# A change to a kernel

A Trainium2 kernel in Tile for eight cores. Each change is traced through the code before it is run; then its result is given, and at the end why.

## The inputs

From the reference program:

~~~python
D_MODEL = 1024
BATCH = 1
SEQ = 256
DEPTH = 1
RG_WIDTH = D_MODEL
RG_BLOCKS = 8
RG_CONV = 4
RG_C = 8.0
SG_WIDTH = D_MODEL
SG_GROUPS = 8
SG_CHUNK = 128
ATT_HEADS = 8
HEAD_DIM = D_MODEL // ATT_HEADS
ATT_WIDTH = ATT_HEADS * HEAD_DIM
MOBA_BLOCK = 256
MOBA_TOPK = 3
Q_CHUNK = 16
D_FF = 3 * D_MODEL
FFN_CONV = 3
LN_EPS = 1e-5
DEEPNORM_ALPHA = (2 * DEPTH) ** 0.25
DEEPNORM_BETA = (8 * DEPTH) ** -0.25
NEG = -1e30
IN_WIDTHS = (RG_WIDTH, RG_WIDTH, SG_WIDTH, SG_WIDTH, ATT_WIDTH, ATT_WIDTH, ATT_WIDTH,
             D_MODEL, D_MODEL, D_MODEL)
D_IN = sum(IN_WIDTHS)
IN_SPLITS = tuple(sum(IN_WIDTHS[:i]) for i in range(1, len(IN_WIDTHS)))
kernel_name = "hybrid_rglru_gmlp_moba_deepnorm"
_first_inputs = setup_float32
_narrow_inputs = setup_float32
~~~

The reference program's inputs, by name, type and shape, before any split over the cores:

~~~text
x: bfloat16 [1, 256, 1024]
w_in: bfloat16 [1, 1024, 10240]
conv_rg_w: bfloat16 [1, 4, 1024]
conv_rg_b: bfloat16 [1, 1024]
w_rgate: bfloat16 [1, 8, 128, 128]
b_rgate: bfloat16 [1, 1024]
w_igate: bfloat16 [1, 8, 128, 128]
b_igate: bfloat16 [1, 1024]
lru_lambda: bfloat16 [1, 1024]
sgu_ln_g: bfloat16 [1, 1024]
sgu_ln_b: bfloat16 [1, 1024]
w_spatial: bfloat16 [1, 8, 128, 128]
b_spatial: bfloat16 [1, 8, 128]
w_out: bfloat16 [1, 1024, 1024]
ln_mix_g: bfloat16 [1, 1024]
ln_mix_b: bfloat16 [1, 1024]
w_ffn_up: bfloat16 [1, 1024, 6144]
conv_ffn_w: bfloat16 [1, 3, 3072]
conv_ffn_b: bfloat16 [1, 3072]
w_ffn_down: bfloat16 [1, 3072, 1024]
ln_ffn_g: bfloat16 [1, 1024]
ln_ffn_b: bfloat16 [1, 1024]
~~~

## The kernel

This version passes the check below.

~~~python
from concourse import bass, mybir
F32 = mybir.dt.float32
BF = mybir.dt.bfloat16
ACT = mybir.ActivationFunctionType
OP = mybir.AluOpType
GROUPS = [list(range(8))]
ALPHA = 2.0 ** 0.25
EPS = 1e-5
SCALE = 128.0 ** -0.5
NEG = -1e30
SV, Q, K, AX, V, SU, AG, GA, GS, GM = 3, 4, 5, 0, 6, 2, 1, 7, 8, 9
LOAD_ORDER = (SV, AX, Q, K, V, SU, AG, GA, GS, GM)
def input_shard_spec():
    ax = ("core_a", "core_b", "hbm")
    return {
        "w_rgate": (None, ax, None, None),
        "w_igate": (None, ax, None, None),
        "w_spatial": (None, ax, None, None),
        "b_spatial": (None, ax, None),
        "conv_rg_w": (None, None, ax),
        "conv_rg_b": (None, ax),
        "b_rgate": (None, ax),
        "b_igate": (None, ax),
        "lru_lambda": (None, ax),
        "sgu_ln_g": (None, ax),
        "sgu_ln_b": (None, ax),
        "w_out": (None, None, ax),
        "conv_ffn_w": (None, None, ax),
        "conv_ffn_b": (None, ax),
        "w_ffn_down": (None, ax, None),
    }
def kernel(tc, ins, outs):
    nc = tc.nc
    E = mybir.EngineType
    with (
        tc.sbuf_pool(name="sb", bufs=1) as sb,
        tc.psum_pool(name="pp", bufs=1) as pp,
    ):
        def P(n, shape=(128, 512), dt=F32):
            return pp.tile(list(shape), dt, name=f"P{n}", tag=f"P{n}")
        def S(name, shape, dt=BF):
            return sb.tile(list(shape), dt, name=name, tag=name)
        stat_all = S("stat_all", [128, 8, 12], F32)
        mer_all = [S(f"mer_all{i}", [128, 8, 128]) for i in range(2)]
        z_all = [S("z_all0", [128, 8, 130]), S("z_all1", [128, 8, 128])]
        zst_all = [S(f"zst_all{i}", [128, 8, 2], F32) for i in range(2)]
        rc = [S(f"rc{i}", [128, 1024]) for i in range(2)]
        fin_all = [S(f"fin_all{i}", [64, 8, 256]) for i in range(2)]
        with tc.collective(
            replica_groups=GROUPS,
            shared_outs=[t[:] for t in (stat_all, *mer_all, *zst_all, *rc, *fin_all)]
            + [t[:, :, 0:128] for t in z_all],
            sems=9,
        ) as cc:
            with tc.manual_schedule(engines={E.PE, E.Activation, E.DVE, E.Pool, E.SP}):
                body(tc, nc, ins, outs, cc, cc.sems, P, S, stat_all, mer_all, z_all, zst_all, rc, fin_all)
def body(tc, nc, ins, outs, cc, sem, P, S, stat_all, mer_all, z_all, zst_all, rc, fin_all):
    ins = {k: v[:] for k, v in ins.items()}
    ve, sc, gp, pe, sy = nc.vector, nc.scalar, nc.gpsimd, nc.tensor, nc.sync
    AXX = mybir.AxisListType.X
    def bcast(dst, src, s, pat, kind="repeat"):
        return cc.remote_dma_broadcast_einops(dst, src, remote_sem=s, **{kind: pat})
    x_sb = S("x_sb", [128, 2, 1024])
    xin = ins["x"][0].rearrange("(i p) c -> p i c", p=128)
    sy.dma_start(out=x_sb[:, 0], in_=xin[:, 0])
    sc.dma_start(out=x_sb[:, 1], in_=xin[:, 1])
    pid_s = sy.partition_id()
    win = ins["w_in"][0].rearrange("(k p) (g c) -> p k g c", p=128, g=10)
    w = {g: S(f"w{g}", [128, 8, 128]) for g in LOAD_ORDER}
    def after(inst, *earlier):
        for e in earlier:
            tc.add_manual_dep(inst.ins, e.ins.name, mybir.DependencyInfo(
                mybir.DependencyClass.Sync, mybir.DependencyReason.DATA), reason="load order")
    def load_w(g, *earlier):
        after(sy.dma_start(out=w[g][:], in_=win[:, :, g, bass.ds(pid_s * 128, 128)]), *earlier)
    vecA = S("vecA", [5, 128])
    vecB = S("vecB", [3, 128])
    vec2 = S("vec2", [30, 128])
    wri = S("wri", [128, 2, 128])
    sc.dma_start(out=vecA[4:5], in_=ins["lru_lambda"])
    sc.dma_start(out=vecA[0:4], in_=ins["conv_rg_w"][0])
    for g in LOAD_ORDER[:3]:
        load_w(g)
    wsrc = S("wsrc", [128, 512])
    ve.memset(wsrc[:], 0.0)
    ident = S("ident", [128, 128])
    ve.memset(ident[:], 1.0)
    gp.affine_select(out=ident[:], in_=ident[:], pattern=[[-1, 128]], compare_op=OP.is_equal,
                     fill=0.0, base=0, channel_multiplier=1)
    gp.dma_start(out=vecB[0:1, :], in_=ins["conv_rg_b"])
    gp.dma_start(out=vecB[1:2, :], in_=ins["b_rgate"])
    gp.dma_start(out=vecB[2:3, :], in_=ins["b_igate"])
    gp.dma_start(out=wri[:, 0], in_=ins["w_rgate"][0, 0])
    gp.dma_start(out=wri[:, 1], in_=ins["w_igate"][0, 0])
    cmask = S("cmask", [128, 128])
    ve.memset(cmask[:], 0.0)
    gp.affine_select(out=cmask[:], in_=cmask[:], pattern=[[-1, 128]], compare_op=OP.is_ge,
                     fill=NEG, base=0, channel_multiplier=1)
    triu = S("triu", [128, 128])
    ve.memset(triu[:], 1.0)
    gp.affine_select(out=triu[:], in_=triu[:], pattern=[[1, 128]], compare_op=OP.is_ge,
                     fill=0.0, base=0, channel_multiplier=-1)
    wsp = S("wsp", [128, 128])
    gp.dma_start(out=wsp[:], in_=ins["w_spatial"][0, 0])
    bs_row = S("bs_row", [1, 128])
    gp.dma_start(out=bs_row[:], in_=ins["b_spatial"][0])
    gp.dma_start(out=vec2[28:29, :], in_=ins["sgu_ln_g"])
    gp.dma_start(out=vec2[29:30, :], in_=ins["sgu_ln_b"])
    gp.dma_start(out=vec2[0:9, :], in_=ins["conv_ffn_w"][0].rearrange("t (m c) -> (t m) c", c=128))
    gp.dma_start(out=vec2[9:12, :], in_=ins["conv_ffn_b"].rearrange("o (m c) -> (o m) c", c=128))
    gp.dma_start(out=vec2[12:20, :], in_=ins["ln_mix_g"].rearrange("o (m c) -> (o m) c", c=128))
    gp.dma_start(out=vec2[20:28, :], in_=ins["ln_mix_b"].rearrange("o (m c) -> (o m) c", c=128))
    scr = S("scr", [128, 1], F32)
    one = S("one", [128, 1], F32)
    ve.memset(one[:], 0.5)
    def table(f):
        sc.activation(scr[:], one[:], f)
    table(ACT.Softplus)
    warm_ps = P(7)
    def warm(n):
        for _ in range(n):
            pe.matmul(warm_ps[:], wsrc[:, 0:128], wsrc[:], start=True, stop=True)
    warm(6)
    ones_r = S("ones_r", [1, 128])
    ve.memset(ones_r[:], 1.0)
    ones_m = S("ones_m", [128, 128])
    ve.memset(ones_m[:], 1.0)
    mhalf = S("mhalf", [128, 1], F32)
    ve.memset(mhalf[:], -0.5)
    xpad = S("xpad", [128, 259])
    ve.memset(xpad[:, 0:3], 0.0)
    hpad = S("hpad", [128, 3, 258])
    ve.memset(hpad[:, :, 0:2], 0.0)
    sel = S("sel", [128, 4, 16, 4])
    ve.memset(sel[:], 0.0)
    zop = [S(f"zop{i}", [128, 8, 16, 4]) for i in range(2)]
    for i in range(2):
        ve.memset(zop[i][:], 0.0)
    inv = S("inv", [128, 1])
    ve.memset(inv[:], 1.0 / 1024)
    epsc = S("epsc", [128, 1], F32)
    ve.memset(epsc[:], EPS)
    pid_v = ve.partition_id()
    identf = S("identf", [128, 128], F32)
    ve.tensor_copy(identf[:], ident[:])
    s16 = S("s16", [128, 16])
    with nc.allow_low_precision("exact 0/1 sums"):
        ve.tensor_reduce(s16[:], ident[:].rearrange("p (r t) -> p t r", t=16), AXX, OP.add)
    for q in range(4):
        ve.tensor_copy(sel[:, q, :, q], s16[:])
    b16 = S("b16", [64, 16], F32)
    ve.tensor_reduce(b16[:], ident[0:64, 0:64].rearrange("p (t q) -> p t q", q=4), AXX, OP.add)
    blk = S("blk", [64, 16, 4], F32)
    ve.tensor_scalar(blk[:], b16[:].unsqueeze(2).broadcast_to([64, 16, 4]), 1.0 / 1024, None, OP.mult)
    selo = S("selo", [128, 16, 4], F32)
    ve.tensor_copy(selo[:], identf[:, bass.ds(pid_v * 16, 16)].unsqueeze(2).broadcast_to([128, 16, 4]))
    xT = S("xT", [128, 8, 256])
    for i in range(2):
        tp = P(i, [128, 8, 128], BF)
        for k in range(8):
            pe.transpose(tp[:, k], x_sb[:, i, k * 128:(k + 1) * 128], ident[:])
        xt_done = ve.tensor_copy(xT[:, 0:4, i * 128:(i + 1) * 128], tp[:, 0:4])
        sc.copy(xT[:, 4:8, i * 128:(i + 1) * 128], tp[:, 4:8])
    load_w(LOAD_ORDER[3], xt_done)
    load_w(LOAD_ORDER[4])
    row4 = S("row4", [4, 4, 256])
    for n, nm in enumerate(("ln_mix_g", "ln_mix_b", "ln_ffn_g", "ln_ffn_b")):
        sy.dma_start(out=row4[:, n], in_=ins[nm].rearrange("o (q c) -> (o q) c", q=4))
    vA = P(2, [128, 6], BF)
    pe.transpose(vA[:, 0:5], vecA[:], ident[0:5, 0:5])
    vca = S("vca", [128, 5], F32)
    ve.tensor_copy(vca[:], vA[:, 0:5])
    sp = S("sp", [128, 1], F32)
    sc.activation(sp[:], vca[:, 4:5], ACT.Softplus, scale=-1.0)
    table(ACT.Gelu_apprx_tanh)
    sp4 = S("sp4", [128, 2], F32)
    ve.tensor_scalar(sp4[:, 0:1], sp[:], 4.0, None, OP.mult)
    ve.tensor_scalar(sp4[:, 1:2], sp[:], -4.0, None, OP.mult)
    dg = S("dg", [128, 4, 128])
    for k in range(4):
        ve.tensor_scalar(dg[:, k], ident[:], vca[:, k:k + 1], None, OP.mult)
    def proj(g, bank):
        ps = P(bank, [128, 256])
        for k in range(8):
            pe.matmul(ps[:], w[g][:, k], xT[:, k], start=(k == 0), stop=(k == 7))
        return ps
    def proj_tok(g, bank):
        ps = P(bank, [128, 2, 128])
        for i in range(2):
            for k in range(8):
                pe.matmul(ps[:, i], xT[:, k, i * 128:(i + 1) * 128], w[g][:, k], start=(k == 0), stop=(k == 7))
        return ps
    svps = proj_tok(SV, 6)
    sv = S("sv", [128, 2, 128], F32)
    sc.activation(sv[:], svps[:], ACT.Gelu_apprx_tanh)
    table(ACT.Exp)
    stat = S("stat", [128, 12], F32)
    for i in range(2):
        st_done = ve.bn_stats(stat[:, i * 6:(i + 1) * 6], sv[:, i])
    for g in LOAD_ORDER[5:]:
        load_w(g, *((st_done,) if g == LOAD_ORDER[5] else ()))
    inc = bcast(stat_all[:], stat[:], sem[0], "R p f -> S p R f")
    cc.wait_inc(sem[0], inc, acquire=[stat_all[:]])
    warm(2)
    ps = proj(AX, 4)
    ve.tensor_copy(xpad[:, 3:259], ps[:])
    vB = P(2, [128, 4], BF)
    pe.transpose(vB[:, 0:3], vecB[:], ident[0:3, 0:3])
    warm(1)
    cps = P(5, [128, 256])
    for k in range(4):
        pe.matmul(cps[:], dg[:, k], xpad[:, k:k + 256], start=(k == 0), stop=(k == 3))
    vcb = S("vcb", [128, 3], F32)
    ve.tensor_copy(vcb[:], vB[:, 0:3])
    xc = S("xc", [128, 256])
    ve.tensor_scalar(xc[:], cps[:], vcb[:, 0:1], None, OP.add)
    hb = S("hb", [128, 2], F32)
    ve.tensor_scalar(hb[:], vcb[:, 1:3], 0.5, None, OP.mult)
    ps = proj(Q, 0)
    qT = S("qT", [128, 256])
    sc.mul(qT[:], ps[:], SCALE)
    rg = P(6, [128, 2, 256])
    for j in range(2):
        pe.matmul(rg[:, j], wri[:, j], xc[:], start=True, stop=True)
    th = S("th", [128, 2, 256], F32)
    for j in range(2):
        sc.activation(th[:, j], rg[:, j], ACT.Tanh, bias=hb[:, j:j + 1], scale=0.5)
    a_t = S("a_t", [128, 256], F32)
    sc.activation(a_t[:], th[:, 0], ACT.Exp, bias=sp4[:, 1:2], scale=sp4[:, 1:2])
    tz = S("tz", [128, 256], F32)
    sc.activation(tz[:], th[:, 0], ACT.Tanh, bias=sp4[:, 0:1], scale=sp4[:, 0:1])
    wps = P(2, [128, 128], BF)
    pe.transpose(wps[:], wsp[:], ident[:])
    wT = S("wT", [128, 128])
    ve.tensor_mul(wT[:], wps[:], triu[:])
    ax_own = S("ax_own", [128, 256], F32)
    ve.tensor_scalar(ax_own[:].unsqueeze(1), xT[:, bass.ds(pid_v, 1), :], ALPHA, None, OP.mult)
    ps = proj(K, 1)
    kT = S("kT", [128, 256])
    ve.tensor_copy(kT[:], ps[:])
    ix = S("ix", [128, 256], F32)
    ve.scalar_tensor_tensor(ix[:], th[:, 1], 1.0, xc[:], OP.add, OP.mult)
    rps = P(3, [128, 2, 128])
    pe.matmul(rps[:, 0], ones_m[:], wT[:], start=True, stop=True)
    pe.matmul(rps[:, 1], ones_r[:], bs_row[:], start=True, stop=True)
    lgs = []
    for i in range(2):
        n = 128 * (i + 1)
        lg = P((2, 4)[i], [128, 256])
        pe.matmul(lg[:, n - 128:n], ident[:], cmask[:], start=True, stop=False, skip_group_check=True)
        lgs.append(lg)
    for i in range(2):
        n = 128 * (i + 1)
        if i:
            pe.matmul(lgs[i][:, 0:128], qT[:, 128:256], kT[:, 0:128], start=False, stop=False, skip_group_check=True)
        pe.matmul(lgs[i][:, n - 128:n], qT[:, i * 128:(i + 1) * 128], kT[:, n - 128:n], start=False, stop=True,
                  skip_group_check=True)
    nmax = S("nmax", [128, 2], F32)
    rsum = S("rsum", [128, 2], F32)
    rinv = S("rinv", [128, 2], F32)
    p = [S(f"p{i}", [128, 128 * (i + 1)]) for i in range(2)]
    pn = [S(f"pn{i}", [128, 128 * (i + 1)]) for i in range(2)]
    asq = S("asq", [128, 256], F32)
    om = S("om", [128, 256], F32)
    for i in range(2):
        n = 128 * (i + 1)
        ve.tensor_reduce(nmax[:, i:i + 1], lgs[i][:, 0:n], AXX, OP.max, negate=True)
        if i == 0:
            ve.tensor_mul(asq[:], a_t[:], a_t[:])
        else:
            ve.scalar_tensor_tensor(om[:], asq[:], 1.0, tz[:], OP.add, OP.mult)
        sc.activation(p[i][:], lgs[i][:, 0:n], ACT.Exp, bias=nmax[:, i:i + 1], accum_out=rsum[:, i:i + 1])
    sq = S("sq", [128, 256], F32)
    table(ACT.Sqrt)
    sc.activation(sq[:], om[:], ACT.Sqrt)
    table(ACT.Gelu_apprx_tanh)
    mv = S("mv", [128, 2, 2], F32)
    sview = stat_all[:].rearrange("p r (i s) -> p i r s", i=2)
    for i in range(2):
        ve.bn_aggr(mv[:, i], sview[:, i])
    ve.tensor_scalar(mv[:, :, 1], mv[:, :, 1], EPS, None, OP.add)
    rs = S("rs", [128, 2], F32)
    gp.tensor_tensor(rs[:], mv[:, :, 1], mhalf[:].broadcast_to([128, 2]), OP.pow)
    for i in range(2):
        ve.reciprocal(rinv[:, i:i + 1], rsum[:, i:i + 1])
        ve.tensor_scalar(pn[i][:], p[i][:], rinv[:, i:i + 1], None, OP.mult)
    ps = proj_tok(V, 5)
    v_sb = S("v_sb", [128, 2, 128])
    ve.tensor_copy(v_sb[:], ps[:])
    supS = proj(SU, 0)
    su = S("su", [128, 256])
    sc.activation(su[:], supS[:], ACT.Gelu_apprx_tanh)
    tps = P(1, [128, 3, 128], BF)
    pT = S("pT", [128, 3, 128])
    for blkno, (i, j) in enumerate(((0, 0), (1, 0), (1, 1))):
        pe.transpose(tps[:, blkno], pn[i][:, j * 128:(j + 1) * 128], ident[:])
    ve.tensor_copy(pT[:], tps[:])
    vn = S("vn", [128, 2, 128])
    for i in range(2):
        ve.tensor_scalar(vn[:, i], sv[:, i], mv[:, i, 0:1], rs[:, i:i + 1], OP.subtract, OP.mult)
    u_t = S("u_t", [128, 256], F32)
    ve.tensor_mul(u_t[:], sq[:], ix[:])
    h_t = S("h_t", [128, 256], F32)
    ve.tensor_tensor_scan(h_t[:], a_t[:], u_t[:], 0.0, OP.mult, OP.add)
    vps2 = P(4, [128, 30], BF)
    pe.transpose(vps2[:], vec2[:], ident[0:30, 0:30])
    vc2 = S("vc2", [128, 30], F32)
    ve.tensor_copy(vc2[:], vps2[:])
    agps = proj(AG, 5)
    ga = S("ga", [128, 256])
    sc.activation(ga[:], agps[:], ACT.Gelu_apprx_tanh)
    rsb = S("rsb", [128, 128], F32)
    bsb = S("bsb", [128, 128], F32)
    ve.tensor_copy(bsb[:], rps[:, 1])
    ve.scalar_tensor_tensor(rsb[:], rps[:, 0], vc2[:, 29:30], bsb[:], OP.mult, OP.add)
    yps = P(2, [128, 256])
    pe.matmul(yps[:, 0:128], v_sb[:, 0], pT[:, 0], start=True, stop=True)
    pe.matmul(yps[:, 128:256], v_sb[:, 0], pT[:, 1], start=True, stop=False)
    pe.matmul(yps[:, 128:256], v_sb[:, 1], pT[:, 2], start=False, stop=True)
    sps = P(6, [128, 256])
    for i in range(2):
        pe.matmul(sps[:, i * 128:(i + 1) * 128], vn[:, i], wT[:], start=True, stop=True)
    ym = S("ym", [128, 256])
    ve.tensor_copy(ym[:], yps[:])
    ys = S("ys", [128, 2, 128])
    for i in range(2):
        ve.scalar_tensor_tensor(ys[:, i], sps[:, i * 128:(i + 1) * 128], vc2[:, 28:29], rsb[:], OP.mult, OP.add)
    ys2 = S("ys2", [128, 256])
    ve.tensor_mul(ys2[:], ys[:].rearrange("p i c -> p (i c)"), su[:])
    ya = S("ya", [128, 256])
    ve.scalar_tensor_tensor(ya[:], h_t[:], 0.5, ga[:], OP.mult, OP.mult)
    gaps = proj(GA, 1)
    tgA = S("tgA", [128, 256])
    sc.activation(tgA[:], gaps[:], ACT.Tanh, scale=0.5)
    mA = S("mA", [128, 256])
    ve.scalar_tensor_tensor(mA[:], tgA[:], 1.0, ya[:], OP.add, OP.mult)
    gsps = proj(GS, 2)
    tgS = S("tgS", [128, 256])
    sc.activation(tgS[:], gsps[:], ACT.Tanh, scale=0.5)
    mS = S("mS", [128, 256])
    ve.scalar_tensor_tensor(mS[:], tgS[:], 1.0, ys2[:], OP.add, OP.mult)
    m01 = S("m01", [128, 256])
    ve.tensor_add(m01[:], mA[:], mS[:])
    half = lambda t, i: t[:, i * 128:(i + 1) * 128]
    tgM = S("tgM", [128, 256])
    mM = S("mM", [128, 256])
    mer = S("mer", [128, 256])
    incs = []
    for i in range(2):
        gmps = P((0, 3)[i], [128, 128])
        for k in range(8):
            pe.matmul(gmps[:], w[GM][:, k], xT[:, k, i * 128:(i + 1) * 128], start=(k == 0), stop=(k == 7))
        sc.activation(half(tgM, i), gmps[:], ACT.Tanh, scale=0.5)
        ve.scalar_tensor_tensor(half(mM, i), half(tgM, i), 1.0, half(ym, i), OP.add, OP.mult)
        mer_done = ve.tensor_add(half(mer, i), half(m01, i), half(mM, i))
        incs.append(bcast(mer_all[i][:], half(mer, i), sem[1 + i], "R p f -> S p R f"))
    for i in range(2):
        cc.wait_inc(sem[1 + i], incs[i], acquire=[mer_all[i][:]])
    wo = S("wo", [128, 8, 128])
    sy.dma_start(out=wo[:], in_=ins["w_out"][0].rearrange("(k p) c -> p k c", p=128))
    wup = S("wup", [128, 2, 8, 384])
    wupd = ins["w_ffn_up"][0].rearrange("(k p) (g c) -> p g k c", p=128, g=2)
    def load_up(g, k, *earlier):
        after(sy.dma_start(out=wup[:, g, k:k + 2], in_=wupd[:, g, k:k + 2, bass.ds(pid_s * 384, 384)]), *earlier)
    for k in (0, 2, 4):
        load_up(0, k)
    load_up(0, 6, mer_done)
    dgf = S("dgf", [128, 9, 128])
    for k in range(9):
        sc.activation(dgf[:, k], ident[:], ACT.Copy, scale=vc2[:, k:k + 1])
    ve.tensor_copy(z_all[0][:, :, 128], vc2[:, 12:20])
    ve.tensor_copy(z_all[0][:, :, 129], vc2[:, 20:28])
    g_own = S("g_own", [128, 2], F32)
    ve.tensor_copy(g_own[:, 0:1], vc2[:, bass.ds(pid_v + 12, 1)])
    ve.tensor_scalar(g_own[:, 1:2], g_own[:, 0:1], 0.5, None, OP.mult)
    axg = S("axg", [128, 256], F32)
    ve.tensor_scalar(axg[:], ax_own[:], g_own[:, 0:1], None, OP.mult)
    oneh = S("oneh", [4, 16, 4])
    ve.tensor_copy(oneh[:], ident[0:4, 0:4].unsqueeze(1).broadcast_to([4, 16, 4]))
    rows = {}
    for n in range(2):
        rps4 = P(5 + n, [64, 2, 256])
        pe.matmul(rps4[:], oneh[:].rearrange("p t q -> p (t q)"), row4[:, 2 * n:2 * n + 2], start=True, stop=True)
        for j, nm in enumerate((("ln_mix_g", "ln_mix_b"), ("ln_ffn_g", "ln_ffn_b"))[n]):
            rows[nm] = S("row_" + nm, [64, 256], F32)
            sc.mul(rows[nm][:], rps4[:, j], ALPHA if nm == "ln_mix_b" else 1.0)
    warm(3)
    mps = [P(i, [128, 128]) for i in range(2)]
    for i in range(2):
        for k in range(8):
            pe.matmul(mps[i][:], wo[:, k], mer_all[i][:, k], start=(k == 0), stop=(k == 7))
    z = S("z", [128, 256])
    gz = S("gz", [128, 256])
    zsq = S("zsq", [128, 256])
    zst = S("zst", [128, 2, 2], F32)
    incs = [0, 0]
    for i in range(2):
        z_done = ve.scalar_tensor_tensor(half(gz, i), mps[i][:], g_own[:, 1:2], half(axg, i), OP.mult, OP.add)
        incs[i] += bcast(z_all[i][:, :, 0:128], half(gz, i), sem[3 + i], "R p f -> S p R f")
        ve.scalar_tensor_tensor(half(z, i), mps[i][:], 0.5, half(ax_own, i), OP.mult, OP.add)
        ve.tensor_mul(half(zsq, i), half(z, i), half(z, i))
    for i in range(2):
        zps = P(2 + i, [128, 2])
        for j, t in enumerate((z, zsq)):
            pe.matmul(zps[:, j:j + 1], half(t, i), inv[:], start=True, stop=True)
        ve.tensor_copy(zst[:, i], zps[:])
        incs[i] += bcast(zst_all[i][:], zst[:, i], sem[3 + i], "R p f -> S p R f")
    warm(3)
    load_up(1, 0, z_done)
    load_up(1, 2)
    load_up(1, 4)
    load_up(1, 6)
    wd = S("wd", [128, 3, 1024])
    sy.dma_start(out=wd[:], in_=ins["w_ffn_down"][0].rearrange("(k p) c -> p k c", p=128))
    for i in range(2):
        cc.wait_inc(sem[3 + i], incs[i], acquire=[z_all[i][:, :, 0:128], zst_all[i][:]])
    cols = (130, 128)
    G = [P(2 * i, [128, 3, cols[i]]) for i in range(2)]
    U = [None] * 2
    fold = [S(f"fold{g}", [2, 3, 128]) for g in range(2)]
    def up(g, i, mis=range(3)):
        if g and mis[0] == 0:
            U[i] = P(2 * i + 1, [128, 3, cols[i]])
        for mi in mis:
            for k in range(8):
                pe.matmul((G, U)[g][i][:, mi], wup[:, g, k, mi * 128:(mi + 1) * 128], z_all[i][:, k],
                          start=(mi == 0 and k == 0), stop=False, skip_group_check=True)
    sbc = [S(f"sbc{g}", [128, 3, 2]) for g in range(2)]
    def rows_a(g):
        ve.tensor_copy(sbc[g][:], (G, U)[g][0][:, :, 128:130])
    def rows_b(g):
        rp = P(5 + g, [2, 3, 128], BF)
        for mi in range(3):
            pe.transpose(rp[:, mi], sbc[g][:, mi], ident[:])
        sc.copy(fold[g][:], rp[:])
    mr = S("mr", [2, 2, 128])
    rstd = S("rstd", [128, 2, 128], F32)
    def close(g, i):
        for mi in range(3):
            pe.matmul((G, U)[g][i][:, mi, 0:128], fold[g][:, mi], mr[:, i], start=False, stop=True,
                      skip_group_check=True)
    sm = S("sm", [128, 2, 2], F32)
    nr = S("nr", [128, 2, 2], F32)
    var = S("var", [128, 2, 1], F32)
    cm = S("cm", [128, 2, 2])
    cr = S("cr", [128, 2, 128], F32)
    def stats_a(i):
        ve.tensor_reduce(sm[:, i], zst_all[i][:].rearrange("p r s -> p s r"), AXX, OP.add)
        ve.tensor_scalar(nr[:, i, 0:1], sm[:, i, 0:1], -1.0, None, OP.mult)
        ve.tensor_scalar(sm[:, i, 1:2], sm[:, i, 1:2], EPS, None, OP.add)
        ve.scalar_tensor_tensor(var[:, i], sm[:, i, 0:1], nr[:, i, 0:1], sm[:, i, 1:2], OP.mult, OP.add)
        gp.tensor_tensor(nr[:, i, 1:2], var[:, i], mhalf[:], OP.pow)
    def own(i):
        for q in range(4):
            ve.tensor_copy(zop[i][:, 2 * q:2 * q + 2, :, q], z_all[i][:, 2 * q:2 * q + 2, bass.ds(pid_v * 16, 16)])
    def stats_b(i):
        ve.tensor_copy(cr[:, i], nr[:, i, 1:2].broadcast_to([128, 128]))
        ve.tensor_copy(cm[:, i, 0:1], nr[:, i, 0:1])
        ve.tensor_mul(cm[:, i, 1:2], var[:, i], nr[:, i, 1:2])
    def stats_c(i):
        bp = P(7, [128, 128])
        pe.matmul(bp[:], cr[:, i], identf[:], start=True, stop=True)
        bm = P(4, [2, 128])
        pe.matmul(bm[:], cm[:, i], ident[:], start=True, stop=True)
        ve.tensor_copy(rstd[:, i], bp[:])
        sc.copy(mr[:, i], bm[:])
    zT = [None] * 2
    osp = [None] * 2
    def own_rows(i):
        zT[i] = P((5, 7)[i], [64, 256])
        for k in range(8):
            pe.matmul(zT[i][:, (k % 2) * 128:(k % 2 + 1) * 128], zop[i][:, k].rearrange("p t q -> p (t q)"), ident[:],
                      start=(k == 0), stop=(k >= 6), skip_group_check=True)
        osp[i] = P(6, [64, 2])
        pe.matmul(osp[i][:], selo[:].rearrange("p t q -> p (t q)"), nr[:, i], start=True, stop=True)
    act = S("act", [128, 3, 2, 128])
    ge = S("ge", [128, 2, 3, 128])
    ur = S("ur", [128, 2, 3, 128])
    rb = lambda i: rstd[:, i].unsqueeze(1).broadcast_to([128, 3, 128])
    def pad(i):
        ve.tensor_mul(hpad[:, :, 2 + i * 128:130 + i * 128], G[i][:, :, 0:128], rb(i))
    def conv(i):
        cps = P(4, [128, 3, 128])
        for mi in range(3):
            for t in range(3):
                pe.matmul(cps[:, mi], dgf[:, t * 3 + mi], hpad[:, mi, t + i * 128:t + i * 128 + 128],
                          start=(t == 0), stop=(t == 2))
        for mi in range(3):
            sc.activation(ge[:, i, mi], cps[:, mi], ACT.Gelu_apprx_tanh, bias=vc2[:, 9 + mi:10 + mi])
    def scale_u(i):
        ve.tensor_mul(ur[:, i], U[i][:, :, 0:128], rb(i))
    def mul_up(i):
        for mi in range(3):
            ve.tensor_mul(act[:, mi, i], ge[:, i, mi], ur[:, i, mi])
    up(0, 0)
    stats_a(0)
    stats_a(1)
    rows_a(0)
    stats_b(0)
    own(0)
    up(0, 1, (0,))
    rows_b(0)
    up(0, 1, (1,))
    stats_c(0)
    stats_b(1)
    own(1)
    up(0, 1, (2,))
    close(0, 0)
    pad(0)
    stats_c(1)
    up(1, 0, (0,))
    close(0, 1)
    conv(0)
    pad(1)
    up(1, 0, (1, 2))
    rows_a(1)
    conv(1)
    rows_b(1)
    up(1, 1, (0, 1))
    close(1, 0)
    scale_u(0)
    up(1, 1, (2,))
    mul_up(0)
    close(1, 1)
    scale_u(1)
    mul_up(1)
    part = [S(f"part{i}", [128, 1024]) for i in range(2)]
    yos = [S(f"yo{i}", [64, 256]) for i in range(2)]
    for i in range(2):
        dps = [P(2 * i + h) for h in range(2)]
        for mi in range(3):
            for h in range(2):
                pe.matmul(dps[h][:], act[:, mi, i], wd[:, mi, h * 512:(h + 1) * 512], start=(mi == 0), stop=(mi == 2))
        ve.tensor_copy(part[i][:, 0:512], dps[0][:])
        sc.copy(part[i][:, 512:1024], dps[1][:])
        own_rows(i)
        ost = S(f"ost{i}", [64, 2], F32)
        ve.tensor_copy(ost[:, 0:1], osp[i][:, 0:1])
        ve.tensor_scalar(ost[:, 1:2], osp[i][:, 1:2], ALPHA, None, OP.mult)
        yt = S(f"yt{i}", [64, 256], F32)
        ve.scalar_tensor_tensor(yt[:], rows["ln_mix_g"][:], ost[:, 0:1], zT[i][:], OP.mult, OP.add)
        ve.scalar_tensor_tensor(yos[i][:], yt[:], ost[:, 1:2], rows["ln_mix_b"][:], OP.mult, OP.add)
        incs[i] = bcast(rc[i][:], part[i][:], sem[5 + i], "R (S t) c -> S (R t) c", kind="rearrange")
    finc = [0, 0]
    fin = [S(f"fin{i}", [64, 256]) for i in range(2)]
    od = outs[0][0].rearrange("(i r t) (q c) -> i (t q) r c", i=2, r=8, q=4)
    fos, mes, r2s, m2s = [None] * 2, [None] * 2, [None] * 2, [None] * 2
    def norm_a(i):
        cc.wait_inc(sem[5 + i], incs[i], acquire=[rc[i][:]])
        fo = fos[i] = P((4, 5)[i], [64, 256])
        pe.matmul(fo[:], ident[0:64, 0:64], yos[i][:], start=True, stop=False, skip_group_check=True)
        for q in range(4):
            pe.matmul(fo[:], sel[:, q].rearrange("p t q -> p (t q)"), rc[i][:, q * 256:(q + 1) * 256],
                      start=False, stop=(q == 3), skip_group_check=True)
        me = mes[i] = S(f"me{i}", [64, 2], F32)
        fsq = S(f"fsq{i}", [64, 256])
        sc.activation(fsq[:], fo[:], ACT.Square, accum_out=me[:, 1:2])
        ve.tensor_reduce(me[:, 0:1], fo[:], AXX, OP.add)
    def norm_b(i):
        sps2 = P((6, 7)[i], [64, 2])
        pe.matmul(sps2[:], blk[:].rearrange("p t q -> p (t q)"), mes[i][:], start=True, stop=True)
        m2 = m2s[i] = S(f"m2{i}", [64, 2], F32)
        ve.tensor_copy(m2[:], sps2[:])
        v2 = S(f"v2{i}", [64, 2], F32)
        ve.tensor_mul(v2[:, 0:1], m2[:, 0:1], m2[:, 0:1])
        ve.scalar_tensor_tensor(v2[:, 1:2], m2[:, 1:2], EPS, v2[:, 0:1], OP.add, OP.subtract)
        r2 = r2s[i] = S(f"r2{i}", [64, 1], F32)
        gp.tensor_tensor(r2[:], v2[:, 1:2], mhalf[0:64], OP.pow)
    n2 = [S(f"n2{i}", [64, 256], F32) for i in range(2)]
    def norm_c(i):
        ve.scalar_tensor_tensor(n2[i][:], fos[i][:], m2s[i][:, 0:1], rows["ln_ffn_g"][:], OP.subtract, OP.mult)
    def norm_d(i):
        ve.scalar_tensor_tensor(fin[i][:], n2[i][:], r2s[i][:], rows["ln_ffn_b"][:], OP.mult, OP.add)
        finc[i] = bcast(fin_all[i][:], fin[i][:], sem[7 + i], "R p f -> S p R f")
    norm_a(0)
    norm_b(0)
    norm_c(0)
    norm_a(1)
    norm_d(0)
    norm_b(1)
    norm_c(1)
    norm_d(1)
    for i in range(2):
        cc.wait_inc(sem[7 + i], finc[i], acquire=[fin_all[i][:]])
        (sy if i == 0 else sc).dma_start(out=od[i], in_=fin_all[i][:])
~~~

## The check

Each version is built for the chip and then run in the instruction-level simulator with its race detector on. The run must end, and the outputs must be finite and agree with the reference within bounds. A version can fail by a data race, a semaphore race, a deadlock, NaN or inf, wrong values, a read of memory that it has not written, or a refusal by the build. The simulator fills memory that was never written with NaN and refuses most reads of bytes that still belong to an earlier tile. Tile gives a tile its slot at its first write; tiles of one tag take their slots in the order in which the code first writes them, while other ready work may be reordered; a deadlock over slots is found when the kernel is built. The race detector takes semaphore waits and drains, with what follows from them, as order. Queue order serves between TensorE's matmuls and transposes, except in the row-tile case below; on another engine it does not order a compute instruction's write after an earlier compute instruction's read, whatever the distance. It also counts as data races, when nothing orders them, two engines on one PSUM bank and 32-partition quadrant, reads included; two matmuls from different row tiles of one tiling mode into one bank and quadrant; and two Pool instructions in which different Q7 cores both read or both write the same 16 partitions, the cores being counted from each operand's start partition. A wait on an engine's compute instruction covers its earlier compute instructions. Most reads of SBUF or PSUM bytes last written under another tensor's name are refused, padding included.

## Change 1, to the kernel above

~~~diff
--- before.py
+++ after.py
@@ -50,7 +50,7 @@
             replica_groups=GROUPS,
             shared_outs=[t[:] for t in (stat_all, *mer_all, *zst_all, *rc, *fin_all)]
             + [t[:, :, 0:128] for t in z_all],
-            sems=9,
+            sems=11,
         ) as cc:
             with tc.manual_schedule(engines={E.PE, E.Activation, E.DVE, E.Pool, E.SP}):
                 body(tc, nc, ins, outs, cc, cc.sems, P, S, stat_all, mer_all, z_all, zst_all, rc, fin_all)
@@ -116,10 +116,10 @@
     def table(f):
         sc.activation(scr[:], one[:], f)
     table(ACT.Softplus)
-    warm_ps = P(7)
-    def warm(n):
+    def warm(n, bank=7):
+        ps = P(bank)
         for _ in range(n):
-            pe.matmul(warm_ps[:], wsrc[:, 0:128], wsrc[:], start=True, stop=True)
+            pe.matmul(ps[:], wsrc[:, 0:128], wsrc[:], start=True, stop=True)
     warm(6)
     ones_r = S("ones_r", [1, 128])
     ve.memset(ones_r[:], 1.0)
@@ -322,18 +322,20 @@
         pe.matmul(sps[:, i * 128:(i + 1) * 128], vn[:, i], wT[:], start=True, stop=True)
     ym = S("ym", [128, 256])
     ve.tensor_copy(ym[:], yps[:])
+    ya = S("ya", [128, 256])
+    ve.scalar_tensor_tensor(ya[:], h_t[:], 0.5, ga[:], OP.mult, OP.mult)
     ys = S("ys", [128, 2, 128])
     for i in range(2):
         ve.scalar_tensor_tensor(ys[:, i], sps[:, i * 128:(i + 1) * 128], vc2[:, 28:29], rsb[:], OP.mult, OP.add)
     ys2 = S("ys2", [128, 256])
     ve.tensor_mul(ys2[:], ys[:].rearrange("p i c -> p (i c)"), su[:])
-    ya = S("ya", [128, 256])
-    ve.scalar_tensor_tensor(ya[:], h_t[:], 0.5, ga[:], OP.mult, OP.mult)
     gaps = proj(GA, 1)
     tgA = S("tgA", [128, 256])
     sc.activation(tgA[:], gaps[:], ACT.Tanh, scale=0.5)
     mA = S("mA", [128, 256])
     ve.scalar_tensor_tensor(mA[:], tgA[:], 1.0, ya[:], OP.add, OP.mult)
+    oneh = S("oneh", [4, 16, 4])
+    ve.tensor_copy(oneh[:], ident[0:4, 0:4].unsqueeze(1).broadcast_to([4, 16, 4]))
     gsps = proj(GS, 2)
     tgS = S("tgS", [128, 256])
     sc.activation(tgS[:], gsps[:], ACT.Tanh, scale=0.5)
@@ -356,6 +358,13 @@
         incs.append(bcast(mer_all[i][:], half(mer, i), sem[1 + i], "R p f -> S p R f"))
     for i in range(2):
         cc.wait_inc(sem[1 + i], incs[i], acquire=[mer_all[i][:]])
+    rows = {}
+    for n in range(2):
+        rps4 = P(5 + n, [64, 2, 256])
+        pe.matmul(rps4[:], oneh[:].rearrange("p t q -> p (t q)"), row4[:, 2 * n:2 * n + 2], start=True, stop=True)
+        for j, nm in enumerate((("ln_mix_g", "ln_mix_b"), ("ln_ffn_g", "ln_ffn_b"))[n]):
+            rows[nm] = S("row_" + nm, [64, 256], F32)
+            sc.mul(rows[nm][:], rps4[:, j], ALPHA if nm == "ln_mix_b" else 1.0)
     wo = S("wo", [128, 8, 128])
     sy.dma_start(out=wo[:], in_=ins["w_out"][0].rearrange("(k p) c -> p k c", p=128))
     wup = S("wup", [128, 2, 8, 384])
@@ -375,16 +384,7 @@
     ve.tensor_scalar(g_own[:, 1:2], g_own[:, 0:1], 0.5, None, OP.mult)
     axg = S("axg", [128, 256], F32)
     ve.tensor_scalar(axg[:], ax_own[:], g_own[:, 0:1], None, OP.mult)
-    oneh = S("oneh", [4, 16, 4])
-    ve.tensor_copy(oneh[:], ident[0:4, 0:4].unsqueeze(1).broadcast_to([4, 16, 4]))
-    rows = {}
-    for n in range(2):
-        rps4 = P(5 + n, [64, 2, 256])
-        pe.matmul(rps4[:], oneh[:].rearrange("p t q -> p (t q)"), row4[:, 2 * n:2 * n + 2], start=True, stop=True)
-        for j, nm in enumerate((("ln_mix_g", "ln_mix_b"), ("ln_ffn_g", "ln_ffn_b"))[n]):
-            rows[nm] = S("row_" + nm, [64, 256], F32)
-            sc.mul(rows[nm][:], rps4[:, j], ALPHA if nm == "ln_mix_b" else 1.0)
-    warm(3)
+    warm(5)
     mps = [P(i, [128, 128]) for i in range(2)]
     for i in range(2):
         for k in range(8):
@@ -393,18 +393,21 @@
     gz = S("gz", [128, 256])
     zsq = S("zsq", [128, 256])
     zst = S("zst", [128, 2, 2], F32)
+    incz = [0, 0]
     incs = [0, 0]
     for i in range(2):
         z_done = ve.scalar_tensor_tensor(half(gz, i), mps[i][:], g_own[:, 1:2], half(axg, i), OP.mult, OP.add)
-        incs[i] += bcast(z_all[i][:, :, 0:128], half(gz, i), sem[3 + i], "R p f -> S p R f")
+        incz[i] = bcast(z_all[i][:, :, 0:128], half(gz, i), sem[3 + i], "R p f -> S p R f")
         ve.scalar_tensor_tensor(half(z, i), mps[i][:], 0.5, half(ax_own, i), OP.mult, OP.add)
-        ve.tensor_mul(half(zsq, i), half(z, i), half(z, i))
-    for i in range(2):
+        sc.activation(half(zsq, i), half(z, i), ACT.Square)
         zps = P(2 + i, [128, 2])
         for j, t in enumerate((z, zsq)):
             pe.matmul(zps[:, j:j + 1], half(t, i), inv[:], start=True, stop=True)
-        ve.tensor_copy(zst[:, i], zps[:])
-        incs[i] += bcast(zst_all[i][:], zst[:, i], sem[3 + i], "R p f -> S p R f")
+        sc.copy(zst[:, i], zps[:])
+        if i == 0:
+            table(ACT.Sqrt)
+    for i in range(2):
+        incs[i] = bcast(zst_all[i][:], zst[:, i], sem[9 + i], "R p f -> S p R f")
     warm(3)
     load_up(1, 0, z_done)
     load_up(1, 2)
@@ -412,8 +415,10 @@
     load_up(1, 6)
     wd = S("wd", [128, 3, 1024])
     sy.dma_start(out=wd[:], in_=ins["w_ffn_down"][0].rearrange("(k p) c -> p k c", p=128))
-    for i in range(2):
-        cc.wait_inc(sem[3 + i], incs[i], acquire=[z_all[i][:, :, 0:128], zst_all[i][:]])
+    cc.wait_inc(sem[3], incz[0], acquire=[z_all[0][:, :, 0:128]])
+    cc.wait_inc(sem[9], incs[0], acquire=[zst_all[0][:]])
+    cc.wait_inc(sem[4], incz[1], acquire=[z_all[1][:]])
+    cc.wait_inc(sem[10], incs[1], acquire=[zst_all[1][:]])
     cols = (130, 128)
     G = [P(2 * i, [128, 3, cols[i]]) for i in range(2)]
     U = [None] * 2
@@ -442,21 +447,24 @@
     sm = S("sm", [128, 2, 2], F32)
     nr = S("nr", [128, 2, 2], F32)
     var = S("var", [128, 2, 1], F32)
+    sd = S("sd", [128, 2, 1], F32)
     cm = S("cm", [128, 2, 2])
     cr = S("cr", [128, 2, 128], F32)
     def stats_a(i):
         ve.tensor_reduce(sm[:, i], zst_all[i][:].rearrange("p r s -> p s r"), AXX, OP.add)
         ve.tensor_scalar(nr[:, i, 0:1], sm[:, i, 0:1], -1.0, None, OP.mult)
-        ve.tensor_scalar(sm[:, i, 1:2], sm[:, i, 1:2], EPS, None, OP.add)
         ve.scalar_tensor_tensor(var[:, i], sm[:, i, 0:1], nr[:, i, 0:1], sm[:, i, 1:2], OP.mult, OP.add)
-        gp.tensor_tensor(nr[:, i, 1:2], var[:, i], mhalf[:], OP.pow)
+        sc.activation(sd[:, i], var[:, i], ACT.Sqrt, bias=epsc[:])
+        if i:
+            table(ACT.Gelu_apprx_tanh)
     def own(i):
         for q in range(4):
             ve.tensor_copy(zop[i][:, 2 * q:2 * q + 2, :, q], z_all[i][:, 2 * q:2 * q + 2, bass.ds(pid_v * 16, 16)])
     def stats_b(i):
+        ve.reciprocal(nr[:, i, 1:2], sd[:, i])
         ve.tensor_copy(cr[:, i], nr[:, i, 1:2].broadcast_to([128, 128]))
         ve.tensor_copy(cm[:, i, 0:1], nr[:, i, 0:1])
-        ve.tensor_mul(cm[:, i, 1:2], var[:, i], nr[:, i, 1:2])
+        ve.tensor_copy(cm[:, i, 1:2], sd[:, i])
     def stats_c(i):
         bp = P(7, [128, 128])
         pe.matmul(bp[:], cr[:, i], identf[:], start=True, stop=True)
@@ -494,36 +502,36 @@
             ve.tensor_mul(act[:, mi, i], ge[:, i, mi], ur[:, i, mi])
     up(0, 0)
     stats_a(0)
-    stats_a(1)
     rows_a(0)
     stats_b(0)
-    own(0)
+    stats_a(1)
     up(0, 1, (0,))
     rows_b(0)
+    stats_c(0)
     up(0, 1, (1,))
-    stats_c(0)
-    stats_b(1)
-    own(1)
-    up(0, 1, (2,))
     close(0, 0)
     pad(0)
+    stats_b(1)
+    up(0, 1, (2,))
     stats_c(1)
     up(1, 0, (0,))
+    conv(0)
     close(0, 1)
-    conv(0)
     pad(1)
+    own(0)
     up(1, 0, (1, 2))
     rows_a(1)
     conv(1)
     rows_b(1)
-    up(1, 1, (0, 1))
+    up(1, 1, (0,))
     close(1, 0)
     scale_u(0)
-    up(1, 1, (2,))
+    up(1, 1, (1, 2))
     mul_up(0)
     close(1, 1)
     scale_u(1)
     mul_up(1)
+    own(1)
     part = [S(f"part{i}", [128, 1024]) for i in range(2)]
     yos = [S(f"yo{i}", [64, 256]) for i in range(2)]
     for i in range(2):
@@ -533,6 +541,9 @@
                 pe.matmul(dps[h][:], act[:, mi, i], wd[:, mi, h * 512:(h + 1) * 512], start=(mi == 0), stop=(mi == 2))
         ve.tensor_copy(part[i][:, 0:512], dps[0][:])
         sc.copy(part[i][:, 512:1024], dps[1][:])
+        incs[i] = bcast(rc[i][:], part[i][:], sem[5 + i], "R (S t) c -> S (R t) c", kind="rearrange")
+    table(ACT.Sqrt)
+    for i in range(2):
         own_rows(i)
         ost = S(f"ost{i}", [64, 2], F32)
         ve.tensor_copy(ost[:, 0:1], osp[i][:, 0:1])
@@ -540,43 +551,49 @@
         yt = S(f"yt{i}", [64, 256], F32)
         ve.scalar_tensor_tensor(yt[:], rows["ln_mix_g"][:], ost[:, 0:1], zT[i][:], OP.mult, OP.add)
         ve.scalar_tensor_tensor(yos[i][:], yt[:], ost[:, 1:2], rows["ln_mix_b"][:], OP.mult, OP.add)
-        incs[i] = bcast(rc[i][:], part[i][:], sem[5 + i], "R (S t) c -> S (R t) c", kind="rearrange")
     finc = [0, 0]
     fin = [S(f"fin{i}", [64, 256]) for i in range(2)]
     od = outs[0][0].rearrange("(i r t) (q c) -> i (t q) r c", i=2, r=8, q=4)
     fos, mes, r2s, m2s = [None] * 2, [None] * 2, [None] * 2, [None] * 2
     def norm_a(i):
         cc.wait_inc(sem[5 + i], incs[i], acquire=[rc[i][:]])
-        fo = fos[i] = P((4, 5)[i], [64, 256])
-        pe.matmul(fo[:], ident[0:64, 0:64], yos[i][:], start=True, stop=False, skip_group_check=True)
-        for q in range(4):
-            pe.matmul(fo[:], sel[:, q].rearrange("p t q -> p (t q)"), rc[i][:, q * 256:(q + 1) * 256],
-                      start=False, stop=(q == 3), skip_group_check=True)
-        me = mes[i] = S(f"me{i}", [64, 2], F32)
+        fo = fos[i] = [P(b, [64, 2, 128]) for b in ((0, 1), (4, 5))[i]]
+        for h in range(2):
+            for q in range(4):
+                pe.matmul(fo[h][:, 0], sel[:, q].rearrange("p t q -> p (t q)"),
+                          rc[i][:, q * 256 + h * 128:q * 256 + (h + 1) * 128], start=(q == 0), stop=False,
+                          skip_group_check=True)
+            pe.matmul(fo[h][:, 0], ident[0:64, 0:64], half(yos[i], h), start=False, stop=True, skip_group_check=True)
+        me = mes[i] = S(f"me{i}", [64, 2, 2], F32)
         fsq = S(f"fsq{i}", [64, 256])
-        sc.activation(fsq[:], fo[:], ACT.Square, accum_out=me[:, 1:2])
-        ve.tensor_reduce(me[:, 0:1], fo[:], AXX, OP.add)
+        for h in range(2):
+            sc.activation(half(fsq, h), fo[h][:, 0], ACT.Square, accum_out=me[:, h, 1:2])
+            ve.tensor_reduce(me[:, 1 - h, 0:1], fo[1 - h][:, 0], AXX, OP.add)
     def norm_b(i):
-        sps2 = P((6, 7)[i], [64, 2])
-        pe.matmul(sps2[:], blk[:].rearrange("p t q -> p (t q)"), mes[i][:], start=True, stop=True)
-        m2 = m2s[i] = S(f"m2{i}", [64, 2], F32)
-        ve.tensor_copy(m2[:], sps2[:])
-        v2 = S(f"v2{i}", [64, 2], F32)
-        ve.tensor_mul(v2[:, 0:1], m2[:, 0:1], m2[:, 0:1])
-        ve.scalar_tensor_tensor(v2[:, 1:2], m2[:, 1:2], EPS, v2[:, 0:1], OP.add, OP.subtract)
-        r2 = r2s[i] = S(f"r2{i}", [64, 1], F32)
-        gp.tensor_tensor(r2[:], v2[:, 1:2], mhalf[0:64], OP.pow)
+        m2 = m2s[i] = P((6, 7)[i], [64, 2])
+        for h in range(2):
+            pe.matmul(m2[:], blk[:].rearrange("p t q -> p (t q)"), mes[i][:, h], start=(h == 0), stop=(h == 1))
+        v2 = S(f"v2{i}", [64, 4], F32)
+        ve.tensor_copy(v2[:, 0:1], m2[:, 0:1])
+        ve.scalar_tensor_tensor(v2[:, 1:2], v2[:, 0:1], v2[:, 0:1], m2[:, 1:2], OP.mult, OP.subtract)
+        sc.activation(v2[:, 2:3], v2[:, 1:2], ACT.Sqrt, bias=epsc[0:64], scale=-1.0)
+        ve.reciprocal(v2[:, 3:4], v2[:, 2:3])
+        r2s[i] = v2[:, 3:4]
+        m2s[i] = v2[:, 0:1]
     n2 = [S(f"n2{i}", [64, 256], F32) for i in range(2)]
     def norm_c(i):
-        ve.scalar_tensor_tensor(n2[i][:], fos[i][:], m2s[i][:, 0:1], rows["ln_ffn_g"][:], OP.subtract, OP.mult)
+        for h in range(2):
+            ve.scalar_tensor_tensor(half(n2[i], h), fos[i][h][:, 0], m2s[i], half(rows["ln_ffn_g"], h), OP.subtract, OP.mult)
     def norm_d(i):
-        ve.scalar_tensor_tensor(fin[i][:], n2[i][:], r2s[i][:], rows["ln_ffn_b"][:], OP.mult, OP.add)
+        ve.scalar_tensor_tensor(fin[i][:], n2[i][:], r2s[i], rows["ln_ffn_b"][:], OP.mult, OP.add)
         finc[i] = bcast(fin_all[i][:], fin[i][:], sem[7 + i], "R p f -> S p R f")
+    warm(2, 2)
     norm_a(0)
     norm_b(0)
     norm_c(0)
+    warm(2, 2)
+    norm_d(0)
     norm_a(1)
-    norm_d(0)
     norm_b(1)
     norm_c(1)
     norm_d(1)
~~~

### Trace

1. Hunks in order.
 - `sems=11`: two more collective semaphores.
 - `warm(n, bank=7)`: a fresh `P(bank)` tile per call, where one `warm_ps` stood.
 - `ya` moves before `ys`. `oneh` moves before `gsps`. The `rows` block (P5, P6) moves before `wo`. `warm(3)` becomes `warm(5)`.
 - z section: `zsq` and the `zst` copy go to ScalarE, the P2/P3 block joins the first loop, and `zst` broadcasts use `sem[9+i]`.
 - The waits split into four.
 - `sd` and Sqrt replace the Pool power in `stats_a`; the reciprocal is in `stats_b`.
 - The FFN call order changes.
 - The tail puts both `rc` broadcasts ahead of `own_rows`. `fo` becomes two tiles per half (P0, P1, then P4, P5), `me` becomes [64,2,2], `m2` stays in P6/P7, and `warm(2, 2)` uses P2.

2. Semaphores. `sems=11` gives indices 0 to 10; the largest used is `sem[9 + i]` with i=1, which is 10. `sem[3]` now gets only the `z_all[0]` broadcast, and its wait uses `incz[0]`, the value that call returned. `sem[4]`/`incz[1]`, `sem[9]`/`incs[0]` and `sem[10]`/`incs[1]` pair the same way. `incs` is overwritten by the `rc` broadcasts, but only after the z waits have consumed it; those feed `sem[5]`, `sem[6]`. No semaphore has two increment sources of different meaning. The acquire `z_all[1][:]` covers [128,8,128], exactly the shared range `0:128`. `z_all[0]` is acquired on `0:128` only, while its columns 128 and 129 are local DVE copies made earlier. The pairing holds.

3. Could the four waits lock the cores? Each core issues gz0, gz1, zst0, zst1. zst0 needs `sc.copy(zst[:, 0], zps[:])`, which needs `zsq` half 0 (ScalarE), `z` half 0 (DVE) and two matmuls. None of these needs a received z. All broadcasts stand in the code before the first wait, so every core can send before it waits.

4. P7 with per-call tiles. The order of first writes is: warm calls 6, 2, 1, 5, 3, then `bp` for i=0 and i=1, `zT[1]`, `m2s[1]`. A warm tile's only accessors are its own matmuls, so its release needs only TensorE, which issued them earlier. `bp` 0 is released by the `rstd` copy. `zT[1]` is released by `yt` for i=1, and `m2s[1]` comes later. No warm tile is read, so contents do not matter.

5. `rows` moved: who writes its inputs? `row4` is filled by four sync DMAs placed far above, and `oneh` by a DVE copy before `gsps`. P5 last held `agps`, released by `ga`; P6 held `sps`, released by the two `ys` instructions. Both precede. The next P5/P6 users are `rows_b`. `ya` needs `h_t` and `ga`, both produced above its new place; `ys` needs `sps`, whose matmuls precede and do not depend on `ya`. Closed.

6. P2 and P3 in the z loop. `zps` i=0 takes P2 after `gsps` (read by `tgS`); i=1 takes P3 after `gmps` i=1 (read by `tgM`). Each is read once, by `sc.copy`, then G[1] takes P2 and U[1] takes P3. `mps` is read by DVE alone. Square on ScalarE takes a bf16 SBUF input and gives a bf16 SBUF output, which is legal. `table(ACT.Sqrt)` only rewrites `scr`.

7. Statistics arithmetic. Before, column 1 was E[z²]+eps, `var` included eps, and `cm` column 1 was var·var^-0.5. Now `var` = −mean²+E[z²], `sd` = sqrt(var+eps) with `bias=epsc[:]`, and `cm` column 1 is a copy of `sd`, the same quantity. `epsc` is F32 and memset near the start. `nr` column 1 is 1/`sd`, written in `stats_b`; its readers are `cr` and `osp`, both later. `sd` is written for each i before `stats_b(i)`. Values agree.

8. Does the new FFN order cycle?
 - DVE: stats_a(0), rows_a(0), stats_b(0), stats_a(1), rstd 0, pad(0), stats_b(1), rstd 1, pad(1), own(0), rows_a(1).
 - ScalarE: sd 0, sd 1, Gelu table, fold 0, mr 0, mr 1, ge for conv(0).
 - TensorE: up(0,0), up(0,1) mi 0, transposes, stats_c(0), mi 1, close(0,0), mi 2, stats_c(1), up(1,0) mi 0, conv(0), close(0,1).

 sd 1 waits only on `var` 1, which follows stats_b(0), which waits on sd 0: forward. close(0,0) needs fold 0 and mr 0, both from earlier TensorE work. conv(0) needs pad(0), which needs close(0,0). pad(1) needs close(0,1). Every edge points back in code order.

9. P4 sequence: `bm` 0, `bm` 1, `cps` 0, `cps` 1, then `fo` for i=1. Both `bm` copies precede conv(0). conv(0) reads `hpad` columns 0 to 129: 0 and 1 are memset, 2 to 129 come from pad(0). conv(1) reads 128 to 257, after pad(1).

10. Split `up` calls. `if g and mis[0] == 0` makes U[1] in `up(1, 1, (0,))`; `(1, 2)` reuses it. The start flag falls only on mi=0, k=0, so bits in P3 are cleared once. close(1,0) now lies between these, but writes P1, another bank. For G[1], close(0,0) writes P0 between mi 1 and mi 2. The Trainium skill's PSUM page states that a starting matmul clears the whole bank on its quadrants; no second start falls in an open accumulating group here.

11. Moved `own`. own(0) and own(1) write `zop` after the memset and before `own_rows`, on DVE, from acquired `z_all`. `own_rows(0)` uses P5 and P6 (after `rows_b`'s fold copies). `own_rows(1)` uses P7 and P6, where P6 waits on the `ost0` reads, which DVE can finish. `part` is complete before each `rc` broadcast.

12. `norm_a(0)`: P0 and P1 last held `dps` of i=0, released by the `part` copies. Each half starts at q=0, accumulates q=1 to 3, then adds the identity product with `yos`; the four `sel` blocks and `half(yos[i], h)` cover columns h·128 on. The reads run ScalarE on fo[0], DVE on fo[1], ScalarE on fo[1], DVE on fo[0]. Could ScalarE and DVE read one bank together? Both touch the same tile, and Tile serializes any same-bank pair of two engines within a tensor, reads included. All four `me` entries are written: h=0 gives [0,1] and [1,0]; h=1 gives [1,1] and [0,0].

13. `norm_b`: two matmuls, start at h=0, sum the halves. `v2` column 0 is the mean; column 1 is mean²−E2; Sqrt with scale −1 and bias eps gives sqrt(var+eps); column 3 is its reciprocal. The `scalar_tensor_tensor` has one PSUM tensor input, `m2`. `m2s[i]` and `r2s[i]` end as F32 SBUF slices, used without extra indexing in `norm_c`/`norm_d`. That matches the earlier result, and `norm_c` reads one PSUM operand.

14. `warm(2, 2)` takes P2 after `dps` of i=1, whose reader `part[1]` stands before; the second call follows the first. `norm_d(0)` before `norm_a(1)` needs only i=0 data. P5 for `fo` i=1 waits on `yt` 0, done earlier; P6 for `m2s[0]` waits on `ost1`, earlier too. SBUF growth is at most a few bytes per partition.

15. Weighing: no slot cycle, unwritten read or semaphore mix-up was found. The riskiest access is the crossed ScalarE/DVE reading of `fo`, closed by `fo[1 - h]` with its tile-tracked bank order. What remains is the unprinted collective code. The forecast is a pass.

Verdict before the run: it passes the check (chance of passing: 87 in 100).

### Result

The version passed the check.

## Why change 1 passed

A near version deadlocked:

~~~text
concourse.bass_interp.DeadlockException: Deadlock detected!
Tile P7_697 (needed by I-698, InstMatmult from kernel.py::470) is waiting for a slot of tag 'P7' (without tag= or offset=, a tile's tag is its name) of pool 'pp' (bufs=1); all of that tag's slots are held by P7_172.
If the tiles on a line above must be live at the same time, raise bufs= for their tag or give some of them another tag.
Core 0, ins I-700, InstMatmult from kernel.py::472 deadlocked waiting for instruction I-698, InstMatmult from kernel.py::470 to start in instruction I-700
[cut]
~~~

From that version to this one:

~~~diff
--- before.py
+++ after.py
@@ -117,8 +117,8 @@
         sc.activation(scr[:], one[:], f)
     table(ACT.Softplus)
-    warm_ps = P(7)
-    def warm(n):
+    def warm(n, bank=7):
+        ps = P(bank)
         for _ in range(n):
-            pe.matmul(warm_ps[:], wsrc[:, 0:128], wsrc[:], start=True, stop=True)
+            pe.matmul(ps[:], wsrc[:, 0:128], wsrc[:], start=True, stop=True)
     warm(6)
     ones_r = S("ones_r", [1, 128])
@@ -588,9 +588,9 @@
         ve.scalar_tensor_tensor(fin[i][:], n2[i][:], r2s[i], rows["ln_ffn_b"][:], OP.mult, OP.add)
         finc[i] = bcast(fin_all[i][:], fin[i][:], sem[7 + i], "R p f -> S p R f")
-    warm(2)
+    warm(2, 2)
     norm_a(0)
     norm_b(0)
     norm_c(0)
-    warm(2)
+    warm(2, 2)
     norm_d(0)
     norm_a(1)
~~~

The easiest place to break was bank 7, whose pool has `bufs=1`: a tile holds the slot until all its accessors are done, the tail's included.

In the near version one `warm_ps = P(7)` served every `warm` call, and `warm(2)` stood twice in the tail. Before the tail the code first writes other P7 tiles: `bp` twice and `zT[1]`. So the single warm tile stayed live past them, while its last matmuls stood behind `bp`'s in the code. The message says P7_697 waits for a slot held by P7_172. Counted from the hunk headers, line 470 is `bp`'s matmul, so I-698 is that matmul; the only P7 tile that the near version first writes before the first `bp` is `warm_ps`, so P7_172 is `warm_ps`. The deciding rule is Tile's release of a tile after its last accessor, where `manual_schedule` holds TensorE to the order of the code; the message supplies the held slot.

Here `ps = P(bank)` inside `warm` makes a tile per call, released after that call's matmuls, and `warm(2, 2)` puts the late ones in P2, after `part[1]` is copied. The kernel before the change also had one `warm_ps`, but its last `warm(3)` preceded the first `bp`. Whether per-call tiles with the tail left in bank 7 would build was not run.

On a chip. No chip run of this version is shown, and a pass in the simulator leaves that open.

The trace in hindsight. Step 4 decided it: it lists P7's first writes and says a warm tile's "only accessors are its own matmuls"; step 14 does the same for P2. Step 1 has two false descriptions. "`fo` becomes two tiles per half": the list gives one tile per half, two per `i` (P0, P1, then P4, P5). "`m2` stays in P6/P7": before, `sps2` was in those banks and `m2` was an SBUF copy of it. Neither touches the verdict. Step 15 names the crossed `fo` reads as the riskiest access, though the near failure lay in the warm tiles; its remaining doubt rests on unprinted collective code. The pass settles, for the check, the split waits, the new call order and those `fo` reads.

To carry over. When a change adds late uses of a helper that writes a one-slot PSUM tag, check whether the helper reuses one tile across calls and whether another tile of that tag is first written between its first and last use.
